# A change to a kernel

A Trainium2 kernel in Tile. Each change is traced through the code before it is run; then its result is given, and at the end why.

## The inputs

From the reference program:

~~~python
D_MODEL = 1024
BATCH = 1
SEQ = 1024
DEPTH = 1
HEAD_DIM = 64
SSM_WIDTH = 3 * D_MODEL // 8
FFT_WIDTH = D_MODEL // 4
ATT_WIDTH = D_MODEL - SSM_WIDTH - FFT_WIDTH
SSM_GROUP = 16
SSM_GROUPS = SSM_WIDTH // SSM_GROUP
SSM_STATE = 64
FFT_HEADS = FFT_WIDTH // HEAD_DIM
N_Q_HEADS = ATT_WIDTH // HEAD_DIM
N_KV_HEADS = 2
GQA_GROUP = N_Q_HEADS // N_KV_HEADS
KV_WIDTH = N_KV_HEADS * HEAD_DIM
IN_WIDTH = SSM_WIDTH + FFT_WIDTH + ATT_WIDTH + 2 * KV_WIDTH
WINDOW = 128
BLOCK = 128
KV_SPAN = 3 * BLOCK
D_FF = ((8 * D_MODEL // 3 + 255) // 256) * 256
DT_MIN = 1e-3
DT_MAX = 1e-1
RMS_EPS = 1e-6
NEG_INF = -1e30
N_ATT_HEADS = 8
ATT_HEAD_DIM = 64
ATT_WIDTH_2 = N_ATT_HEADS * ATT_HEAD_DIM
KV_LATENT = 128
IDX_HEADS = 4
IDX_DIM = 64
TOPK_MAX = 256
Q_BLOCK = 128
N_MLP_GROUPS = 8
MLP_GROUP_DIM = 64
MLP_WIDTH = N_MLP_GROUPS * MLP_GROUP_DIM
CHUNK = 128
MIX_WIDTH = ATT_WIDTH_2 + MLP_WIDTH
D_FF_2 = 2816
DEEPNORM_ALPHA = float((2 * DEPTH) ** 0.25)
LN_EPS = 1e-5
def setup_inputs(seed=0):
    out = dict(first_inputs(seed))
    for name, value in second_inputs(seed + 1).items():
        if name != "x":
            out[name + "_2"] = value
    return out
def setup_inputs(seed=0):
    import zlib
    import numpy as np
    out = dict(_drawn_inputs(seed))
    spreads = {}
    factors = {'lam_re': 6.665, 'kv_norm_g_2': 2.704}
    for name, (base, spread) in spreads.items():
        noise = np.random.default_rng([zlib.crc32(name.encode()), seed]).standard_normal(out[name].shape)
        drawn = base * np.exp(spread * noise) if base else spread * noise
        out[name] = __import__('jax').numpy.asarray(drawn.astype(out[name].dtype))
    for name, factor in factors.items():
        out[name] = (out[name] * factor).astype(out[name].dtype)
    return out
~~~

## The kernel

This version passes the check below. Parts that the changes do not touch are left out, as marked.

~~~python
from contextlib import ExitStack
import numpy as np
import concourse.bass as bass
import concourse.tile as tile
from concourse import mybir
F32 = mybir.dt.float32
F32R = mybir.dt.float32r
I32 = mybir.dt.int32
AF = mybir.ActivationFunctionType
OP = mybir.AluOpType
AX = mybir.AxisListType.X
S = 1024
D = 1024
KT = 8
NF = 22
FF = 2816
ALPHA = float(2.0 ** 0.25)
LN_EPS = 1e-5
RMS_EPS = 1e-6
class Kern:
    def __init__(self, tc, A, C, out, ctx):
        self.tc, self.nc, self.A, self.C, self.out = tc, tc.nc, A, C, out
        self.cst = ctx.enter_context(tc.tile_pool(name="cst", bufs=1))
        self.xt = ctx.enter_context(tc.tile_pool(name="xt", bufs=1))
        self.accp = ctx.enter_context(tc.tile_pool(name="accp", bufs=1))
# ... lines 26 to 29 left out
        self.xh = self.xt.tile([128, KT, S], F32R, name="xh")
        self.xl = self.xt.tile([128, KT, S], F32R, name="xl")
        self.acc = self.accp.tile([128, 8, 1024], F32, name="acc")
        self.ident = self.cst.tile([128, 128], F32, name="ident")
        self.nc.sync.dma_start(out=self.ident, in_=C["ident"])
    def bankA(self, shape, dt=F32):
        return self.psA.tile(shape, dt, name="bA", tag="bA")
    def bankB(self, shape, dt=F32):
        return self.psB.tile(shape, dt, name="bB", tag="bB")
    def copy(self, out, in_, scale=None):
        if scale is None:
            self.nc.scalar.activation(out=out, in_=in_, func=AF.Copy)
        else:
            self.nc.scalar.activation(out=out, in_=in_, func=AF.Copy, scale=scale)
    def tt(self, out, a, b, op):
        self.nc.vector.tensor_tensor(out=out, in0=a, in1=b, op=op)
    def ts(self, out, a, s1, op0, s2=None, op1=None):
        if op1 is None:
            self.nc.vector.tensor_scalar(out=out, in0=a, scalar1=s1, scalar2=None, op0=op0)
        else:
            self.nc.vector.tensor_scalar(out=out, in0=a, scalar1=s1, scalar2=s2, op0=op0, op1=op1)
    def stt(self, out, a, s, b, op0, op1):
        self.nc.vector.scalar_tensor_tensor(out=out, in0=a, scalar=s, in1=b, op0=op0, op1=op1)
    def split(self, hi, lo, src):
        self.copy(hi, src)
        self.tt(lo, src, hi.bitcast(F32), OP.subtract)
    def mm3(self, out, wh, wl, xh, xl, start, stop):
        mm = self.nc.tensor.matmul
        mm(out, lhsT=wh, rhs=xh, start=start, stop=False)
        mm(out, lhsT=wh, rhs=xl, start=False, stop=False)
        mm(out, lhsT=wl, rhs=xh, start=False, stop=stop)
    def acc_tile(self, t, n=None):
        a = self.acc[:, t, :]
        return a if n is None else a.rearrange("p (n d) -> p n d", n=n)
    def raw(self, shape):
        return self.wp.tile(list(shape), F32, name="wr", tag="wr", bufs=3)
    def load_cols(self, w, c0, n=256):
        r = self.raw([128, KT, n])
        self.nc.sync.dma_start(out=r, in_=w[:, c0:c0 + n].rearrange("(k p) c -> p k c", p=128))
        return r
    def load_rows(self, w, r0, n=2):
        r = self.raw([128, n, 1024])
        self.nc.sync.dma_start(out=r, in_=w[r0:r0 + n * 128, :].rearrange("(k p) c -> p k c", p=128))
        return r
    def wsplit(self, src, shape):
        h = self.wp.tile(list(shape), F32R, name="wh", tag="wh", bufs=4)
# ... lines 76 to 83 stand in the diff
        for _ in range(3):
            self.tt(t, y, v, OP.mult)
            self.tt(t, t, y, OP.mult)
# ... lines 87 to 96 stand in the diff
                ps = self.bankB([128, 512])
                for j in range(2):
                    (gh, gl), (h, l) = gs[j], ws[j]
                    nc.tensor.matmul(ps, lhsT=gh[:, tk], rhs=h[:, cols], start=j == 0, stop=False)
                    nc.tensor.matmul(ps, lhsT=gh[:, tk], rhs=l[:, cols], start=False, stop=False)
                    nc.tensor.matmul(ps, lhsT=gl[:, tk], rhs=h[:, cols], start=False, stop=j == 1)
                if first:
                    self.copy(acc[:, t, cols], ps)
                else:
# ... lines 106 to 187 stand in the diff
        self.ones = cst.tile([128, 128], F32, name="ones")
        nc.vector.memset(self.ones, 1.0)
        parts = [("c", 8), ("b_ada", 48), ("g_pre_mix", 8), ("g_pre_ffn", 8), ("ln1_g_2", 8), ("ln1_b_2", 8),
                 ("ln2_g_2", 8), ("ln2_b_2", 8), ("g_post_mix", 8), ("g_post_ffn", 8)]
        self.col_at, n = {}, 0
        self.cols = cst.tile([128, 120], F32, name="cols")
        with self.tc.tile_pool(name="sv", bufs=1) as pool:
            rows = pool.tile([120, 128], F32, name="rows")
            for name, m in parts:
                nc.scalar.dma_start(out=rows[n:n + m, :], in_=A[name][0].rearrange("(r p) -> r p", p=128))
# ... lines 198 to 200 left out
            nc.tensor.transpose(ps, rows, self.ident[:120, :120])
            self.copy(self.cols, ps)
    def col(self, name, k, n=1):
        at = self.col_at[name] + k
        return self.cols[:, at:at + n]
    def mod_part(self, j, pool):
        a = pool.tile([128, 1024], F32, name="modp", tag="modp", bufs=1)
        for k in range(0, KT, 2):
            r = self.raw([128, 2, 1024])
            self.nc.sync.dma_start(out=r, in_=self.A["w_ada"][0, k * 128:(k + 2) * 128, j * 1024:(j + 1) * 1024]
                                   .rearrange("(k p) c -> p k c", p=128))
            for i in range(2):
                cc = self.col("c", k + i)
                if k + i == 0:
                    self.ts(a, r[:, i, :], cc, OP.mult)
                else:
                    self.stt(a, r[:, i, :], cc, a, OP.mult, OP.add)
        return a
    def mod_cols(self, j, out, pool):
        a = self.mod_part(j, pool)
        ps = self.bankB([128, 8])
# ... lines 222 to 224 left out
        self.tt(out, ps, self.col("b_ada", 8 * j, 8), OP.add)
    def mod_rows(self, j, gain, pool):
        g = pool.tile([128, 8], F32, name="mcol", tag="mcol")
        self.mod_cols(j, g, pool)
        self.tt(g, g, self.col(gain, 0, 8), OP.mult)
        ps = self.bankB([8, 128])
# ... lines 231 to 236 left out
    def to_xt(self, xs, pair, xh, xl, pool, scale=None, bias=None, n=KT, at=0):
        nc = self.nc
        tk = slice(pair * 256, pair * 256 + 256)
        for k in range(0, n, 2):
            d = slice(at + k, at + k + 2)
            ps = self.bankB([128, 2, 256])
            for i in range(2):
                for t in range(2):
                    nc.tensor.transpose(ps[:, i, t * 128:(t + 1) * 128], xs[t][:, (k + i) * 128:(k + i + 1) * 128],
                                        self.ident)
            if scale is None:
# ... lines 248 to 256 stand in the diff
    def ssm_params(self, pool):
        nc, A, tc = self.nc, self.A, self.tc
        tt, ts, stt = self.tt, self.ts, self.stt
        N = 24
        self.Bb = pool.tile([128, 2, N, 16], F32, name="Bb")
        self.PW = pool.tile([128, 2, 9, N], F32, name="PW")
        self.BK = pool.tile([128, 2, 7, N], F32, name="BK")
        self.rho = pool.tile([128, N], F32, name="rho")
        self.Ct = pool.tile([128, 2, 12, 16], F32, name="Ct")
        self.dsk = pool.tile([32, 12, 16], F32, name="dsk")
        with tc.tile_pool(name="sp", bufs=1) as tp:
# ... lines 268 to 271 left out
            rows = tmp(shape=(N, 3, 128))
            ld = tmp(shape=(N, 2))
            nc.scalar.dma_start(out=rows[:, 0, :], in_=A["lam_re"][0].rearrange("d (g h) p -> (d g) (h p)", h=2))
            nc.scalar.dma_start(out=rows[:, 1, :], in_=A["lam_im"][0].rearrange("d (g h) p -> (d g) (h p)", h=2))
            nc.scalar.dma_start(out=ld, in_=A["log_dt"][0].rearrange("d (g h) -> (d g) h", h=2))
            nc.vector.tensor_copy(out=rows[:, 2, :].rearrange("n (h p) -> n h p", h=2),
                                  in_=ld[:, :, None].to_broadcast([N, 2, 64]))
            ps = self.bankB([128, 3, N])
            for i in range(3):
                nc.tensor.transpose(ps[:, i, :], rows[:, i, :], self.ident[:N, :N])
# ... lines 282 to 285 left out
            for i, nm in enumerate(("b_re", "b_im")):
                nc.scalar.dma_start(out=Braw[:, i], in_=A[nm][0].rearrange("d (g h) p c -> (h p) (d g) c", h=2))
            Crow = tmp(shape=(96, 2, 2, 128))
            for i, nm in enumerate(("c_re", "c_im")):
# ... lines 290 to 292 left out
            for h in range(2):
                nc.scalar.dma_start(out=self.dsk[h * 16:h * 16 + 16], in_=A["d_skip"].rearrange(
                    "o (g h c) -> o h g c", h=2, c=16)[:, h].to_broadcast([16, 12, 16]))
            m16 = tmp(shape=(32, 16))
            nc.scalar.dma_start(out=m16, in_=self.C["m16"])
            tt(self.dsk, self.dsk, m16[:, None, :].to_broadcast([32, 12, 16]), OP.mult)
# ... lines 299 to 304 left out
            def exp(out, x):
# ... lines 306 to 310 left out
                stt(r, k, -0.693359375, r, OP.mult, OP.add)
                stt(r, k, 2.12194440054690583e-4, r, OP.mult, OP.add)
                ts(p, r, 1.0 / 5040, OP.mult)
                for c in (1.0 / 720, 1.0 / 120, 1.0 / 24, 1.0 / 6, 0.5, 1.0):
                    stt(p, p, c, r, OP.add, OP.mult)
# ... lines 316 to 326 left out
            t, n, r, r2, sn, cs, b0, b1, q0 = (tmp() for _ in range(9))
# ... lines 328 to 330 left out
            stt(r, n, -1.5703125, th, OP.mult, OP.add)
            stt(r, n, -4.837512969970703e-4, r, OP.mult, OP.add)
            stt(r, n, -7.54978995489188e-8, r, OP.mult, OP.add)
            tt(r2, r, r, OP.mult)
            ts(sn, r2, 2.7557313707070068e-06, OP.mult)
            for c in (-0.00019841269841201856, 0.008333333333331650, -0.16666666666666666):
                stt(sn, sn, c, r2, OP.add, OP.mult)
            stt(sn, sn, 1.0, r, OP.add, OP.mult)
            ts(cs, r2, 2.48015872888517045e-05, OP.mult)
            for c in (-0.00138888888873056412, 0.0416666666666666019, -0.5):
                stt(cs, cs, c, r2, OP.add, OP.mult)
# ... lines 342 to 411 left out
    def ssm_weights(self, b, pool, E):
        nc = self.nc
        q0 = 4 * b
        def tt(o, a, c, op):
            E.tensor_tensor(out=o, in0=a, in1=c, op=op)
# ... lines 417 to 422 left out
        uv = pool.tile([128, 2, 8, 64], F32, name="suv", tag="tmp")
        u, v = uv[:, 0], uv[:, 1]
        ri_t = pool.tile([128, 2112], F32, name="prep", tag="RI")
        w2 = ri_t[:, 0:576].rearrange("p (q e c) -> p q e c", q=4, e=9)
# ... lines 427 to 503 left out
    def ssm_u(self, b, ps, pool):
        nc = self.nc
        up = pool.tile([128, 8, 128], F32, name="up", tag="up")
# ... lines 507 to 511 left out
        nc, tt = self.nc, self.tt
# ... lines 513 to 577 left out
        ps = self.bankA([128, 8, 128])
# ... lines 579 to 595 left out
    def fft_weights(self, pool, sc):
        nc, C = self.nc, self.C
        cw = pool.tile([128, 2, 2, 128], F32, name="cw")
# ... lines 599 to 603 left out
        ps = self.bankB([128, 2, 2, 64])
# ... lines 605 to 612 left out
        nc, C, tt = self.nc, self.C, self.tt
# ... lines 614 to 638 left out
        ps = self.bankB([1, 256])
# ... lines 640 to 659 left out
    def window(self, qT, kz, v, ch, cl, pool):
        nc, A, C = self.nc, self.A, self.C
# ... lines 662 to 667 left out
        for n in range(8):
            kb = [m for m in (n - 1, n, n + 1) if 0 <= m < 8]
            W = 128 * len(kb)
            off = (kb[0] - n + 1) * 128
            P = [self.wp.tile([128, 2, 384], F32, name="P", tag=tg, bufs=4) for tg in ("wh", "wl", "wh")]
            st = pool.tile([128, 5, 6], F32, name="st", tag="st", bufs=2)
            for h in range(6):
# ... lines 675 to 678 left out
                bias = ba[:, h, off:off + W] if h < 5 else bb[:, off:off + W]
# ... lines 680 to 707 left out
    def proj(self, unit, xh, xl):
        h, l = unit
        ps = self.bankA([128, 2, 512])
        for half in range(2):
            c = slice(half * 512, half * 512 + 512)
            for k in range(KT):
                self.mm3(ps[:, half, :], h[:, k, :], l[:, k, :], xh[:, k, c], xl[:, k, c], k == 0, k == KT - 1)
        return ps
    def flat(self, ps):
        return ps.rearrange("p a n -> p (a n)")
    def mixer1(self):
        tc, nc, A, C, cst = self.tc, self.nc, self.A, self.C, self.cst
        xh, xl = self.xh, self.xl
        p1 = tc.tile_pool(name="p1", bufs=1)
        with p1 as pp:
            gs = cst.tile([128, 8], F32, name="gs_m")
            sh = cst.tile([128, 8], F32, name="sh_m")
            xs = []
            with tc.tile_pool(name="n1", bufs=1) as pool:
                for t in range(8):
                    a = self.acc_tile(t)
                    nc.sync.dma_start(out=a, in_=A["x"][0, t * 128:(t + 1) * 128, :])
                    xs.append(a)
                self.mod_cols(0, sh, pool)
                self.mod_cols(1, gs, pool)
                self.stt(gs, gs, 1.0, self.col("g_pre_mix", 0, 8), OP.add, OP.mult)
                self.first_norm(xs, range(8), pool)
                for pair in range(4):
                    self.to_xt(xs[2 * pair:2 * pair + 2], pair, xh, xl, pool, gs, sh)
            self.ssm_params(pp)
            w = A["w_in"][0]
            def unit(r, j):
                return self.wsplit(r[:, :, j * 128:(j + 1) * 128], [128, KT, 128])
# ... lines 741 to 745 left out
            with tc.tile_pool(name="ssm", bufs=1) as pool:
                Ud = []
                r = self.load_cols(w, 0)
                Ud.append(self.ssm_u(0, self.proj(unit(r, 0), xh, xl), pool))
                Ud.append(self.ssm_u(1, self.proj(unit(r, 1), xh, xl), pool))
                r = self.load_cols(w, 256)
                Ud.append(self.ssm_u(2, self.proj(unit(r, 0), xh, xl), pool))
                W = self.ssm_weights(0, pool, nc.vector)
                self.ssm_scan(0, Ud[0], W, pool, yT[0])
                self.copy(fT[0], self.flat(self.proj(unit(r, 1), xh, xl)))
                r = self.load_cols(w, 512, 128)
                self.copy(fT[1], self.flat(self.proj(unit(r, 0), xh, xl)))
                r = self.load_cols(w, 1024)
                ps = self.flat(self.proj(unit(r, 0), xh, xl))
                for i in range(2):
                    a, z = slice(i * 64, i * 64 + 64), slice(64 - i * 64, 128 - i * 64)
                    self.copy(kz[i][a], ps[a])
                    nc.gpsimd.memset(kz[i][z], 0.0)
                ps = self.flat(self.proj(unit(r, 1), xh, xl))
                vt = pool.tile([128, 1024], F32, name="vt", tag="up")
                self.copy(vt, ps)
                ps = self.bankA([128, 8, 128])
# ... lines 768 to 770 left out
                ra, rb = self.load_cols(w, 640, 192), self.load_cols(w, 832, 192)
                for j in range(3):
                    h = self.wp.tile([128, KT, 128], F32R, name="wh", tag="wh", bufs=4)
                    l = self.wp.tile([128, KT, 128], F32R, name="wl", tag="wl", bufs=4)
                    for i, rr in enumerate((ra, rb)):
                        c = slice(i * 64, i * 64 + 64)
                        self.split(h[:, :, c], l[:, :, c], rr[:, :, j * 64:j * 64 + 64])
                    self.copy(qT[j], self.flat(self.proj((h, l), xh, xl)), scale=0.125)
                ch, cl = xh, xl
                yT[1] = None
                with tc.tile_pool(name="fft", bufs=1) as fp:
                    sc = self.raw([128, 1668])
                    cw = self.fft_weights(fp, sc)
                    self.fft(fT, cw, ch, cl, sc)
                for b in (1, 2):
                    yT[b] = self.acc_tile(4 + b)
                    W = self.ssm_weights(b, pool, nc.vector)
                    self.ssm_scan(b, Ud[b], W, pool, yT[b])
            with tc.tile_pool(name="att", bufs=1) as pool:
                self.window(qT, kz, v, ch, cl, pool)
                self.ssm_glu(yT, ch, cl, pool)
    def first_norm(self, xs, ts_, pool, n=4):
        ts_ = list(ts_)
        for a in range(0, len(ts_), n):
            g = ts_[a:a + n]
            ss = pool.tile([128, len(g)], F32, name="ss", tag="ss", bufs=2)
            for i, t in enumerate(g):
                junk = self.bankA([128, 1024])
                self.sumsq(ss[:, i:i + 1], xs[t], junk)
            self.ts(ss, ss, 1.0 / D, OP.mult, RMS_EPS, OP.add)
# ... lines 801 to 807 stand in the diff
        self.ts(ss, ss, 1.0 / D, OP.mult, RMS_EPS, OP.add)
        r = self.rsqrt(pool, ss, 1, tag)
        self.stt(junk, y, r[:, 0:1], gt, OP.mult, OP.mult)
        self.tt(out, junk, x, OP.add)
    def mixer1_out(self):
        tc, nc, A = self.tc, self.nc, self.A
        ch, cl = self.xh, self.xl
        w = A["w_out"][0]
        self.x1d = self.dram.tile([S, D], F32, name="x1d")
        with tc.tile_pool(name="wo", bufs=1) as pool:
            gs = self.cst.tile([128, 8], F32, name="gs_f")
            sh = self.cst.tile([128, 8], F32, name="sh_f")
            with tc.tile_pool(name="md", bufs=1) as mp:
                row = self.mod_rows(2, "g_post_mix", mp)
                self.mod_cols(3, sh, mp)
                self.mod_cols(4, gs, mp)
                self.stt(gs, gs, 1.0, self.col("g_pre_ffn", 0, 8), OP.add, OP.mult)
            W = []
            for k in range(0, KT, 2):
                r = self.raw([128, 2, 1024])
# ... lines 828 to 835 left out
                for i in range(2):
                    if k + i < 4:
                        W.append(self.wsplit(r[:, i, :], [128, 1024]))
                    else:
                        h = pool.tile([128, 1024], F32R, name=f"oh{k + i}")
                        l = pool.tile([128, 1024], F32R, name=f"ol{k + i}")
                        self.split(h, l, r[:, i, :])
                        W.append((h, l))
            gt = self.raw([128, 1024])
            nc.gpsimd.dma_start(out=gt, in_=row.to_broadcast([128, 1024]))
            xs = []
            for t in range(8):
                x = self.acc_tile(t)
                nc.sync.dma_start(out=x, in_=A["x"][0, t * 128:(t + 1) * 128, :])
                tk = slice(t * 128, (t + 1) * 128)
                ps = self.bankA([128, 2, 512])
                for half in range(2):
                    c = slice(half * 512, half * 512 + 512)
                    for i, k in enumerate((3, 4, 5, 6, 7, 0, 1, 2)):
                        h, l = W[k]
                        nc.tensor.matmul(ps[:, half, :], lhsT=ch[:, k, tk], rhs=h[:, c], start=i == 0, stop=False)
                        nc.tensor.matmul(ps[:, half, :], lhsT=ch[:, k, tk], rhs=l[:, c], start=False, stop=False)
                        nc.tensor.matmul(ps[:, half, :], lhsT=cl[:, k, tk], rhs=h[:, c], start=False, stop=i == 7)
                self.residual(self.flat(ps), gt, x, x, pool, "r1", 2)
                nc.gpsimd.dma_start(out=self.x1d[tk, :], in_=x)
                xs.append(x)
                if t % 2:
                    self.first_norm2(xs[t - 1:t + 1], pool)
                    self.to_xt(xs[t - 1:t + 1], t // 2, ch, cl, pool, gs, sh)
    def first_norm2(self, xs, pool):
        ss = pool.tile([128, len(xs)], F32, name="ss2", tag="ss2", bufs=2)
        for i, x in enumerate(xs):
            junk = self.t4(pool, 2)
            self.sumsq(ss[:, i:i + 1], x, junk)
        self.ts(ss, ss, 1.0 / D, OP.mult, RMS_EPS, OP.add)
        r = self.rsqrt(pool, ss, len(xs), "fn2")
        for i, x in enumerate(xs):
            self.ts(x, x, r[:, i:i + 1], OP.mult)
    def ffn1(self):
        tc, nc, A = self.tc, self.nc, self.A
        xh, xl, acc = self.xh, self.xl, self.acc
        wu = A["w_up"][0]
        with tc.tile_pool(name="ffc", bufs=1) as pool:
            cw = pool.tile([128, 176], F32, name="cw")
            rows = pool.tile([88, 2, 128], F32, name="cwr")
            for i in range(4):
                src = A["conv_w"][0, i] if i < 3 else A["conv_b"][0]
                nc.scalar.dma_start(out=rows[(i % 2) * 44:(i % 2) * 44 + 44, i // 2, :],
                                    in_=src.rearrange("(r p) -> r p", p=128))
            ps = self.bankB([128, 2, 88])
# ... lines 886 to 910 stand in the diff
                if t == 0:
# ... lines 912 to 918 stand in the diff
                pair.append(x)
# ... lines 920 to 926 stand in the diff
        w = A["w_in_2"][0]
        tt, ts, stt, copy = self.tt, self.ts, self.stt, self.copy
        off = {}
        n = 0
        for b in range(2, 8):
            off[b] = n
            n += (b + 1) * 128
        with tc.tile_pool(name="p2", bufs=1) as p2:
            cc = self.raw([128, 2048])
            cn, cT = cc[:, :1024].rearrange("p (t c) -> p t c", t=8), cc[:, 1024:]
# ... lines 937 to 939 left out
            with tc.tile_pool(name="p3", bufs=1) as p3:
# ... lines 941 to 943 left out
                t4 = [p3.tile([128, 1024], F32, name=f"q{i}", tag=f"q{i}") for i in range(4)]
                r = self.load_cols(w, 896, 68)
                h = self.wp.tile([128, KT, 128], F32R, name="wh", tag="wh", bufs=4)
                l = self.wp.tile([128, KT, 128], F32R, name="wl", tag="wl", bufs=4)
                nc.gpsimd.memset(h[:, :, 68:].bitcast(F32), 0.0)
                nc.gpsimd.memset(l[:, :, 68:].bitcast(F32), 0.0)
                self.split(h[:, :, :68], l[:, :, :68], r)
                kw = self.acc_tile(7)
                copy(kw, self.flat(self.proj((h, l), xh, xl)))
                kz = [t4[2], t4[3]]
# ... lines 954 to 957 left out
                ps = self.bankA([128, 8, 128])
                for t in range(8):
                    nc.tensor.transpose(ps[:, t, :], kw[:, t * 128:(t + 1) * 128], ident)
                copy(wi, ps[:, :, 64:68], scale=0.5)
                r = self.load_cols(w, 640, 256)
                for j in range(2):
                    copy(t4[j], self.flat(self.proj(self.wsplit(r[:, :, j * 128:(j + 1) * 128], [128, KT, 128]),
                                                    xh, xl)))
                for b in range(2, 8):
                    W = (b + 1) * 128
                    s = sc[:, off[b]:off[b] + W]
                    for hd in range(4):
                        ps = self.bankA([128, 1024])
                        for a in range(0, W, 512):
                            e = min(W, a + 512)
                            nc.tensor.matmul(ps[:, a:e], lhsT=t4[hd // 2][:, b * 128:(b + 1) * 128],
                                             rhs=kz[hd % 2][:, a:e], start=True, stop=True)
                        rl = p3.tile([128, 1024], F32, name="rl", tag="rl", bufs=2)
                        nc.scalar.activation(out=rl[:, :W], in_=ps[:, :W], func=AF.Relu, scale=0.125)
                        if hd == 0:
                            ts(s, rl[:, :W], wi[:, b, 0:1], OP.mult)
                        else:
                            stt(s, rl[:, :W], wi[:, b, hd:hd + 1], s, OP.mult, OP.add)
                r = self.load_cols(w, 512, 128)
                ct = self.acc_tile(6)
                copy(ct, self.flat(self.proj(self.wsplit(r, [128, KT, 128]), xh, xl)))
                ps = self.bankA([128, 8, 128])
# ... lines 985 to 987 left out
                nc.gpsimd.dma_start(out=kvg, in_=A["kv_norm_g_2"].to_broadcast([128, 128]))
# ... lines 989 to 993 left out
                ts(ss, ss, 1.0 / 128, OP.mult, LN_EPS, OP.add)
                rr = self.rsqrt(p2, ss, 8, "c")
                tt(cn, cn, rr[:, :, None].to_broadcast([128, 8, 128]), OP.mult)
                tt(cn, cn, kvg[:, None, :].to_broadcast([128, 8, 128]), OP.mult)
                ps = self.bankA([128, 8, 128])
# ... lines 999 to 1002 left out
                for q in range(4):
                    r = self.load_cols(w, 964 + 256 * q, 256)
                    ws = [self.wsplit(r[:, 4 * i:4 * i + 4, :], [128, 4, 256]) for i in range(2)]
                    for t in range(8):
                        tk = slice(t * 128, (t + 1) * 128)
                        ps = self.bankB([128, 256])
                        for k in range(KT):
                            hh, ll = ws[k // 4][0][:, k % 4, :], ws[k // 4][1][:, k % 4, :]
                            self.mm3(ps, xh[:, k, tk], xl[:, k, tk], hh, ll, k == 0, k == KT - 1)
                        nc.scalar.activation(out=acc[:, t, q * 256:(q + 1) * 256], in_=ps, func=AF.Gelu_apprx_tanh)
                for j2 in range(2):
                    r = self.load_cols(w, 256 * j2, 256)
                    for j in range(2):
                        copy(t4[2 * j2 + j], self.flat(self.proj(self.wsplit(
# ... lines 1017 to 1037 left out
    def topk(self, sc, off, caus, pool):
        nc = self.nc
        tt, ts, stt = self.tt, self.ts, self.stt
# ... lines 1041 to 1043 left out
        keep = caus[:, 2, :]
# ... lines 1045 to 1082 left out
        one = self.ones[:, 0:1]
        for i, b in enumerate(B):
            W = (b + 1) * 128
# ... lines 1086 to 1093 left out
    def gmlp(self, pool):
        nc, A, C, acc = self.nc, self.A, self.C, self.acc
# ... lines 1096 to 1106 left out
        ps = self.bankA([128, 8, 128])
        for i in range(8):
            nc.tensor.transpose(ps[:, i, :], wr[:, i, :], self.ident)
        self.tt(wsT, ps, tri[:, None, :].to_broadcast([128, 8, 128]), OP.mult)
        bs = pool.tile([128, 8], F32, name="bs")
        ps = self.bankB([128, 8])
        nc.tensor.transpose(ps, br, self.ident[:8, :8])
        self.copy(bs, ps)
        mv = pool.tile([128, 8, 2], F32, name="gmv")
        for t in range(8):
            st = pool.tile([128, 6], F32, name="gst", tag="gst", bufs=2)
            nc.vector.bn_stats(out=st, in_=acc[:, t, 512:])
            nc.vector.bn_aggr(out=mv[:, t, :], in_=st)
        v = pool.tile([128, 8], F32, name="gv")
        self.ts(v, mv[:, :, 1], LN_EPS, OP.add)
        r = self.rsqrt(pool, v, 8, "g")
        for t in range(8):
            x = acc[:, t, 512:]
            self.ts(x, x, mv[:, t, 0:1], OP.subtract, r[:, t:t + 1], OP.mult)
            nc.gpsimd.tensor_tensor(out=x, in0=x, in1=g, op=OP.mult)
            nc.gpsimd.tensor_tensor(out=x, in0=x, in1=b, op=OP.add)
        for i in range(8):
            ps = self.bankB([128, 8, 64])
            c = slice(i * 64, i * 64 + 64)
            for t in range(8):
                nc.tensor.matmul(ps[:, t, :], lhsT=wsT[:, i, :], rhs=acc[:, t, 512 + i * 64:576 + i * 64],
                                 start=True, stop=True)
            self.stt(acc[:, :, c], ps, bs[:, i:i + 1], acc[:, :, c], OP.add, OP.mult)
        for p in range(4):
            self.to_xt([acc[:, 2 * p, :], acc[:, 2 * p + 1, :]], p, self.xh, self.xl, None, n=4, at=4)
    def sparse(self, sc, off, caus, cn, cT, wuv, pool):
        nc, acc, xh, xl = self.nc, self.acc, self.xh, self.xl
        for b in range(8):
            W = (b + 1) * 128
            tk = slice(b * 128, (b + 1) * 128)
            po = self.bankB([128, 4, 128])
            for hh in range(2):
                P = [self.wp.tile([128, 1024], F32, name="P", tag=("wh", "wl")[hd % 2], bufs=4) for hd in range(4)]
                st = pool.tile([128, 4, 4], F32, name="sst", tag="sst", bufs=2)
                for i in range(4):
                    hd = 4 * hh + i
                    ps = self.bankA([128, 1024])
                    for a in range(0, W, 512):
                        e = min(W, a + 512)
                        nc.tensor.matmul(ps[:, a:e], lhsT=acc[:, hd, tk], rhs=cT[:, a:e], start=True, stop=True)
                    if b < 2:
                        bias = caus[:, 1 - b:2, :].rearrange("p a b -> p (a b)")
                    else:
                        bias = sc[:, off[b]:off[b] + W]
                    nc.vector.tensor_tensor_reduce(out=P[i][:, :W], in0=ps[:, :W], in1=bias, scale=1.0,
                                                   scalar=-3.0e38, op0=OP.add, op1=OP.max,
                                                   accum_out=st[:, 0, i:i + 1])
                self.ts(st[:, 1, :], st[:, 0, :], -1.0, OP.mult)
                for i in range(4):
                    p = P[i][:, :W]
                    nc.scalar.activation(out=p, in_=p, func=AF.Exp, bias=st[:, 1, i:i + 1],
                                         accum_out=st[:, 2, i:i + 1])
                nc.vector.reciprocal(out=st[:, 3, :], in_=st[:, 2, :])
                for i in range(4):
                    p = P[i][:, :W]
                    self.ts(p, p, st[:, 3, i:i + 1], OP.mult)
# ... lines 1168 to 1178 left out
                for i in range(4):
                    hd = 4 * hh + i
                    r = slice((hd % 2) * 64, (hd % 2) * 64 + 64)
                    nc.tensor.matmul(po[r, hd // 2, :], lhsT=wuv[:, hd, :], rhs=ol[:, i, :], start=True, stop=True)
            self.split(xh[:, 0:4, tk], xl[:, 0:4, tk], po)
    def mixer2_out(self):
        tc, nc, A = self.tc, self.nc, self.A
        xh, xl, acc = self.xh, self.xl, self.acc
        w = A["w_out_2"][0]
        with tc.tile_pool(name="wo2", bufs=1) as pool:
            W = []
            for k in range(0, KT, 2):
                r = self.load_rows(w, k * 128)
                for i in range(2):
                    if k + i < 4:
                        W.append(self.wsplit(r[:, i, :], [128, 1024]))
                    else:
                        h = pool.tile([128, 1024], F32R, name=f"oh{k + i}")
# ... lines 1197 to 1202 stand in the diff
                nc.sync.dma_start(out=acc[:, t, :], in_=self.x2d[tk, :])
                ps = self.bankA([128, 2, 512])
                for half in range(2):
                    c = slice(half * 512, half * 512 + 512)
                    for k in range(KT):
                        h, l = W[k]
# ... lines 1209 to 1215 stand in the diff
        self.small_vectors()
        self.mixer1()
# ... lines 1218 to 1227 stand in the diff
    ang = 2 * np.pi * ((i[:, None] * i[None, :]) % 1024) / 1024
    h = np.arange(64)
    ah = 2 * np.pi * ((h[:, None] * h[None, :]) % 64) / 64
    dfth = np.zeros((128, 2, 128))
    for a, fn in enumerate((np.cos, np.sin)):
        for b in range(2):
            dfth[b * 64:b * 64 + 64, a, b * 64:b * 64 + 64] = fn(ah) / 256
    alt = np.ones((128, 516))
    alt[:, :512] = (-1.0) ** i
    alt[:, 512:514] = ((-1.0) ** np.arange(128))[:, None]
# ... lines 1238 to 1255 left out
_INS = [
    "x", "c", "w_ada", "b_ada", "g_pre_mix", "g_post_mix", "g_pre_ffn", "g_post_ffn", "w_in", "lam_re", "lam_im",
    "log_dt", "b_re", "b_im", "c_re", "c_im", "d_skip", "w_glu", "w_fft", "sink", "w_out", "w_up", "conv_w", "conv_b",
    "w_down", "ffn1_w1_2", "ffn1_w3_2", "ffn1_w2_2", "ln1_g_2", "ln1_b_2", "w_in_2", "kv_norm_g_2", "w_uk_2",
    "w_uv_2", "gmlp_ln_g_2", "gmlp_ln_b_2", "gmlp_ws_2", "gmlp_bs_2", "w_out_2", "ln2_g_2", "ln2_b_2", "ffn2_w1_2",
    "ffn2_w3_2", "ffn2_w2_2", "ln3_g_2", "ln3_b_2",
]
def kernel(**inputs):
# ... lines 1264 to 1268 left out
    A = {n: nc.dram_tensor("in_" + n, a.shape, F32, kind="ExternalInput").ap() for n, a in arrays.items()}
    C = {n: nc.dram_tensor("const_" + n, a.shape, F32, kind="ExternalInput").ap() for n, a in consts.items()}
# ... lines 1271 to 1278 left out
~~~

## The check

Each version is built for the chip and then run in the instruction-level simulator with its race detector on. The run must end, and the outputs must be finite and agree with the reference within bounds. A version can fail by a data race, a semaphore race, a deadlock, NaN or inf, wrong values, a read of memory that it has not written, or a refusal by the build. The simulator fills memory that was never written with NaN and refuses most reads of bytes that still belong to an earlier tile. Tile gives a tile its slot at its first write; tiles of one tag take their slots in the order in which the code first writes them, while other ready work may be reordered; a deadlock over slots is found when the kernel is built.

## Change 1, to the kernel above

~~~diff
--- before.py
+++ after.py
@@ -76,8 +76,9 @@
         l = self.wp.tile(list(shape), F32R, name="wl", tag="wl", bufs=4)
         self.split(h, l, src)
         return h, l
-    def rsqrt(self, pool, v, n, tag):
-        y = pool.tile([128, n], F32, name="rs_y", tag=tag + "y", bufs=2)
+    def rsqrt(self, pool, v, n, tag, y=None):
+        if y is None:
+            y = pool.tile([128, n], F32, name="rs_y", tag=tag + "y", bufs=2)
         t = pool.tile([128, n], F32, name="rs_t", tag=tag + "t", bufs=2)
         self.ts(t.bitcast(I32), v.bitcast(I32), 1, OP.logical_shift_right)
         self.ts(y.bitcast(I32), t.bitcast(I32), -1.0, OP.mult, float(0x5f3759df), OP.add)
@@ -87,10 +88,9 @@
             self.ts(t, t, -0.5, OP.mult, 1.5, OP.add)
             self.tt(y, y, t, OP.mult)
         return y
-    def down(self, f0, gs, raw, first, after):
+    def down(self, gs, ws, first, after, tiles=range(8)):
         nc, acc = self.nc, self.acc
-        ws = [self.wsplit(raw[:, j, :], [128, 1024]) for j in range(2)]
-        for t in range(8):
+        for t in tiles:
             tk = slice(t * 128, (t + 1) * 128)
             for half in range(2):
                 cols = slice(half * 512, half * 512 + 512)
@@ -106,82 +106,106 @@
                     self.tt(acc[:, t, cols], acc[:, t, cols], ps, OP.add)
             if after:
                 after(t)
-    def ffn(self, up, loads, w2, first, after):
+    def ffn(self, up, loads, w2, first, after, cut, early=None):
+        def w2s(rd):
+            return [self.wsplit(rd[:, j, :], [128, 1024]) for j in range(2)]
         pend = None
         for f in range(0, NF, 2):
             r = loads(f)
             rd = self.load_rows(w2, f * 128)
-            g0 = up(f, *r)
+            u0 = up(f, *r)
+            for step in u0[1]:
+                step()
             if pend:
-                self.down(*pend, first and pend[0] == 0, None)
-            g1 = up(f + 1, *r)
-            pend = (f, (g0, g1), rd)
-        self.down(*pend, False, after)
+                self.down(pend[0], w2s(pend[1]), first and f == 2, None)
+            elif early:
+                early()
+            u1 = up(f + 1, *r)
+            gs = (u0[0], u1[0])
+            if f + 2 < NF:
+                for step in u1[1]:
+                    step()
+            else:
+                ws = None
+                for step, tiles in zip(u1[1], (range(cut), range(cut, 8))):
+                    step()
+                    ws = ws or w2s(rd)
+                    self.down(gs, ws, False, after, tiles)
+            pend = (gs, rd)
     def gparts(self, pool):
         return (pool.tile([128, S], F32R, name="gh", tag="gh", bufs=3),
                 pool.tile([128, S], F32R, name="gl", tag="gl", bufs=3))
     def t4(self, pool, bufs):
         return pool.tile([128, 1024], F32, name="t4", tag="t4", bufs=bufs)
-    def swiglu(self, w1, w3, w2, ln, last, keep=2.0 * ALPHA, spill=None):
+    def swiglu(self, w1, w3, w2, ln, last, spill=None, early=None):
         tc, nc = self.tc, self.nc
         xh, xl = self.xh, self.xl
         with tc.tile_pool(name="ff", bufs=1) as pool:
             def up(f, r1, r3):
                 j = f % 2
-                u1 = self.wsplit(r1[:, :, j * 128:(j + 1) * 128], [128, KT, 128])
-                u3 = self.wsplit(r3[:, :, j * 128:(j + 1) * 128], [128, KT, 128])
+                us = []
                 gh, gl = self.gparts(pool)
-                for half in range(2):
+                def step(half):
+                    if not us:
+                        us.extend(self.wsplit(r[:, :, j * 128:(j + 1) * 128], [128, KT, 128]) for r in (r1, r3))
                     cols = slice(half * 512, half * 512 + 512)
                     ps = self.bankA([128, 2, 512])
-                    for i, (h, l) in enumerate((u1, u3)):
+                    for i, (h, l) in enumerate(us):
                         for k in range(KT):
                             self.mm3(ps[:, i, :], h[:, k, :], l[:, k, :], xh[:, k, cols], xl[:, k, cols],
                                      k == 0, k == KT - 1)
-                    g = self.t4(pool, 4)
+                    g = self.t4(pool, 5)
                     nc.scalar.activation(out=g[:, :512], in_=ps[:, 0, :], func=AF.Silu)
                     self.tt(g[:, 512:], g[:, :512], ps[:, 1, :], OP.mult)
                     self.split(gh[:, cols], gl[:, cols], g[:, 512:])
-                return gh, gl
-            tail = self.ln_tail(pool, ln, 4.0 * LN_EPS, last, keep, spill)
-            self.ffn(up, lambda f: (self.load_cols(w1, f * 128), self.load_cols(w3, f * 128)), w2, False, tail)
-    def ln_tail(self, pool, ln, eps, last, keep=2.0 * ALPHA, spill=None):
+                return (gh, gl), (lambda: step(0), lambda: step(1))
+            tail = self.ln_tail(pool, ln, 4.0 * LN_EPS, last)
+            self.ffn(up, lambda f: (self.load_cols(w1, f * 128), self.load_cols(w3, f * 128)), w2, False, tail, 4,
+                     early)
+            if spill is not None:
+                for t in range(8):
+                    nc.gpsimd.dma_start(out=spill[t * 128:(t + 1) * 128, :], in_=self.acc[:, t, :])
+    def ln_rows(self, ln, scale=1.0):
+        rows = self.raw([128, 2, 1024])
+        for i in range(2):
+            self.nc.gpsimd.dma_start(out=rows[:, i, :], in_=self.A[ln[i]].to_broadcast([128, 1024]))
+        if scale != 1.0:
+            self.copy(rows, rows, scale=scale)
+        return rows[:, 0, :], rows[:, 1, :]
+    def ln_apply(self, out, t, g, b):
+        z = self.acc[:, t, :]
+        self.stt(out, z, self.mv[:, t, 0:1], g, OP.subtract, OP.mult)
+        self.stt(out, out, self.rstd[:, t:t + 1], b, OP.mult, OP.add)
+    def ln_tail(self, pool, ln, eps, last):
         nc, acc = self.nc, self.acc
         gb = []
+        self.mv = self.cst.tile([128, 8, 2], F32, name="mv", tag="mv", bufs=2)
+        self.rstd = self.cst.tile([128, 8], F32, name="rstd", tag="rstd", bufs=2)
+        mv, rstd = self.mv, self.rstd
         def after(t):
+            st = pool.tile([128, 2, 6], F32, name="bst", tag="bst", bufs=2)
+            for h in range(2):
+                nc.vector.bn_stats(out=st[:, h, :], in_=acc[:, t, h * 512:h * 512 + 512])
+            nc.vector.bn_aggr(out=mv[:, t, :], in_=st.rearrange("p a b -> p (a b)"))
             if t % 2 == 0:
                 return
-            if not gb:
-                rows = self.raw([128, 2, 1024])
-                for i in range(2):
-                    nc.gpsimd.dma_start(out=rows[:, i, :], in_=self.A[ln[i]].to_broadcast([128, 1024]))
-                if not last and keep != 1.0:
-                    self.copy(rows, rows, scale=keep)
-                gb.append(rows)
-            g, b = gb[0][:, 0, :], gb[0][:, 1, :]
-            mv = pool.tile([128, 2, 2], F32, name="mv", tag="mv", bufs=2)
-            for i in range(2):
-                st = pool.tile([128, 2, 6], F32, name="bst", tag="bst", bufs=2)
-                for h in range(2):
-                    nc.vector.bn_stats(out=st[:, h, :], in_=acc[:, t - 1 + i, h * 512:h * 512 + 512])
-                nc.vector.bn_aggr(out=mv[:, i, :], in_=st.rearrange("p a b -> p (a b)"))
+            if last and not gb:
+                gb.extend(self.ln_rows(ln))
             v = pool.tile([128, 2], F32, name="lnv", tag="lnv", bufs=2)
-            self.ts(v, mv[:, :, 1], eps, OP.add)
-            r = self.rsqrt(pool, v, 2, "ln")
+            self.ts(v, mv[:, t - 1:t + 1, 1], eps, OP.add)
+            self.rsqrt(pool, v, 2, "ln", rstd[:, t - 1:t + 1])
+            if last:
+                for i in (t - 1, t):
+                    o = self.t4(pool, 5)
+                    self.ln_apply(o, i, *gb)
+                    nc.sync.dma_start(out=self.out[0, i * 128:(i + 1) * 128, :], in_=o)
+                return
             xs = []
-            for i in range(2):
-                x = self.t4(pool, 4)
-                self.ts(x, acc[:, t - 1 + i, :], mv[:, i, 0:1], OP.subtract, r[:, i:i + 1], OP.mult)
+            for i in (t - 1, t):
+                x = self.t4(pool, 5)
+                self.ts(x, acc[:, i, :], mv[:, i, 0:1], OP.subtract, rstd[:, i:i + 1], OP.mult)
                 xs.append(x)
-            if not last:
-                self.to_xt(xs, t // 2, self.xh, self.xl, pool, self.col(ln[0], 0, 8), self.col(ln[1], 0, 8))
-            for i in range(2):
-                o = acc[:, t - 1 + i, :]
-                nc.gpsimd.tensor_tensor(out=o, in0=xs[i], in1=g, op=OP.mult)
-                nc.gpsimd.tensor_tensor(out=o, in0=o, in1=b, op=OP.add)
-                dst = self.out[0] if last else spill
-                if dst is not None:
-                    nc.sync.dma_start(out=dst[(t - 1 + i) * 128:(t + i) * 128, :], in_=o)
+            self.to_xt(xs, t // 2, self.xh, self.xl, pool, self.col(ln[0], 0, 8), self.col(ln[1], 0, 8))
         return after
     def small_vectors(self):
         nc, A, cst = self.nc, self.A, self.cst
@@ -248,9 +272,9 @@
                 self.split(xh[:, d, tk], xl[:, d, tk], ps)
             else:
                 hf = pool.tile([128, 2, 256], F32, name="hf", tag="hf", bufs=2)
-                for i in range(2):
-                    nc.scalar.activation(out=hf[:, i, :], in_=ps[:, i, :], func=AF.Identity,
-                                         scale=scale[:, k + i:k + i + 1], bias=bias[:, k + i:k + i + 1])
+                nc.scalar.activation(out=hf[:, 0, :], in_=ps[:, 0, :], func=AF.Identity, scale=scale[:, k:k + 1],
+                                     bias=bias[:, k:k + 1])
+                self.ts(hf[:, 1, :], ps[:, 1, :], scale[:, k + 1:k + 2], OP.mult, bias[:, k + 1:k + 2], OP.add)
                 self.split(xh[:, d, tk], xl[:, d, tk], hf)
     def sumsq(self, out, x, junk):
         self.nc.scalar.activation(out=junk, in_=x, func=AF.Square, accum_out=out)
@@ -801,7 +825,7 @@
             r = self.rsqrt(pool, ss, len(g), "fn")
             for i, t in enumerate(g):
                 self.ts(xs[t], xs[t], r[:, i:i + 1], OP.mult)
-    def residual(self, y, gt, x, out, pool, tag, bufs=4):
+    def residual(self, y, gt, x, out, pool, tag, bufs=5):
         ss = pool.tile([128, 1], F32, name="rss", tag=tag + "s", bufs=2)
         junk = self.t4(pool, bufs)
         self.sumsq(ss, y, junk)
@@ -886,25 +910,52 @@
             for i in range(2):
                 nc.tensor.transpose(ps[:, i, :], rows[:, i, :], self.ident[:88, :88])
             self.copy(cw, ps.rearrange("p a b -> p (a b)"))
-            def conv(ps, j):
-                ps = self.flat(ps)
-                u = self.t4(pool, 4)
-                nc.scalar.activation(out=u, in_=ps, func=AF.Identity, scale=cw[:, 44 + j:45 + j],
+            def conv(u, ps, j, a, e):
+                nc.scalar.activation(out=u[:, a:e], in_=ps[:, a:e], func=AF.Identity, scale=cw[:, 44 + j:45 + j],
                                      bias=cw[:, 132 + j:133 + j])
-                self.stt(u[:, 1:], ps[:, :1023], cw[:, j:j + 1], u[:, 1:], OP.mult, OP.add)
-                self.stt(u[:, :1023], ps[:, 1:], cw[:, 88 + j:89 + j], u[:, :1023], OP.mult, OP.add)
-                return u
+                b = max(a, 1)
+                self.stt(u[:, b:e], ps[:, b - 1:e - 1], cw[:, j:j + 1], u[:, b:e], OP.mult, OP.add)
+                self.stt(u[:, b - 1:e - 1], ps[:, b:e], cw[:, 88 + j:89 + j], u[:, b - 1:e - 1], OP.mult, OP.add)
             def up(f, rg, rv):
                 j = (f % 2) * 128
-                ug = self.wsplit(rg[:, :, j:j + 128], [128, KT, 128])
-                uv = self.wsplit(rv[:, :, j:j + 128], [128, KT, 128])
-                g = conv(self.proj(ug, xh, xl), f)
-                nc.scalar.activation(out=g, in_=g, func=AF.Gelu_apprx_tanh)
-                v = conv(self.proj(uv, xh, xl), NF + f)
-                self.tt(g, g, v, OP.mult)
                 gh, gl = self.gparts(pool)
-                self.split(gh, gl, g)
-                return gh, gl
+                us, ps, uv = [], [], []
+                def mm(i, half):
+                    c = slice(half * 512, half * 512 + 512)
+                    h, l = us[i]
+                    for k in range(KT):
+                        self.mm3(ps[i][:, half, :], h[:, k, :], l[:, k, :], xh[:, k, c], xl[:, k, c], k == 0,
+                                 k == KT - 1)
+                def glu(a, e):
+                    g, v = uv
+                    nc.scalar.activation(out=g[:, a:e], in_=g[:, a:e], func=AF.Gelu_apprx_tanh)
+                    self.tt(g[:, a:e], g[:, a:e], v[:, a:e], OP.mult)
+                    self.split(gh[:, a:e], gl[:, a:e], g[:, a:e])
+                def begin():
+                    us.extend(self.wsplit(r[:, :, j:j + 128], [128, KT, 128]) for r in (rg, rv))
+                def whole():
+                    begin()
+                    for i, c in enumerate((f, NF + f)):
+                        ps.append(self.bankA([128, 2, 512]))
+                        mm(i, 0)
+                        mm(i, 1)
+                        uv.append(self.t4(pool, 5))
+                        conv(uv[i], self.flat(ps[i]), c, 0, 1024)
+                    glu(0, 1024)
+                def one():
+                    begin()
+                    for i, c in enumerate((f, NF + f)):
+                        ps.append(self.bankA([128, 2, 512]))
+                        mm(i, 0)
+                        uv.append(self.t4(pool, 5))
+                        conv(uv[i], self.flat(ps[i]), c, 0, 512)
+                    glu(0, 384)
+                def two():
+                    for i, c in enumerate((f, NF + f)):
+                        mm(i, 1)
+                        conv(uv[i], self.flat(ps[i]), c, 512, 1024)
+                    glu(384, 1024)
+                return (gh, gl), ((one, two) if f == NF - 1 else (whole,))
             gt = []
             pair = []
             def tail(t):
@@ -912,7 +963,7 @@
                     row = self.mod_rows(5, "g_post_ffn", pool)
                     gt.append(self.raw([128, 1024]))
                     nc.gpsimd.dma_start(out=gt[0], in_=row.to_broadcast([128, 1024]))
-                x = self.t4(pool, 4)
+                x = self.t4(pool, 5)
                 nc.gpsimd.dma_start(out=x, in_=self.x1d[t * 128:(t + 1) * 128, :])
                 self.residual(acc[:, t, :], gt[0], x, x, pool, "r2")
                 self.copy(acc[:, t, :], x, scale=2.0 * ALPHA)
@@ -920,7 +971,7 @@
                 if t % 2:
                     self.to_xt(pair[-2:], t // 2, xh, xl, pool)
             self.ffn(up, lambda f: (self.load_cols(wu, f * 128), self.load_cols(wu, FF + f * 128)), A["w_down"][0],
-                     True, tail)
+                     True, tail, 3)
     def mixer2(self):
         tc, nc, A, C = self.tc, self.nc, self.A, self.C
         xh, xl, acc, ident = self.xh, self.xl, self.acc, self.ident
@@ -1197,6 +1248,8 @@
                         l = pool.tile([128, 1024], F32R, name=f"ol{k + i}")
                         self.split(h, l, r[:, i, :])
                         W.append((h, l))
+            mv, rstd = self.mv, self.rstd
+            g1, b1 = self.ln_rows(("ln1_g_2", "ln1_b_2"), ALPHA)
             tail = self.ln_tail(pool, ("ln2_g_2", "ln2_b_2"), LN_EPS, False)
             for t in range(8):
                 tk = slice(t * 128, (t + 1) * 128)
@@ -1209,7 +1262,10 @@
                         nc.tensor.matmul(ps[:, half, :], lhsT=xh[:, k, tk], rhs=h[:, c], start=k == 0, stop=False)
                         nc.tensor.matmul(ps[:, half, :], lhsT=xh[:, k, tk], rhs=l[:, c], start=False, stop=False)
                         nc.tensor.matmul(ps[:, half, :], lhsT=xl[:, k, tk], rhs=h[:, c], start=False, stop=k == 7)
-                self.tt(acc[:, t, :], acc[:, t, :], self.flat(ps), OP.add)
+                z = acc[:, t, :]
+                self.stt(z, z, mv[:, t, 0:1], g1, OP.subtract, OP.mult)
+                self.stt(z, z, rstd[:, t:t + 1], b1, OP.mult, OP.add)
+                self.tt(z, z, self.flat(ps), OP.add)
                 tail(t)
     def run(self):
         A = self.A
@@ -1218,10 +1274,15 @@
         self.mixer1_out()
         self.ffn1()
         self.x2d = self.dram.tile([S, D], F32, name="x2d")
-        self.swiglu(A["ffn1_w1_2"][0], A["ffn1_w3_2"][0], A["ffn1_w2_2"][0], ("ln1_g_2", "ln1_b_2"), False, ALPHA,
-                    self.x2d)
+        self.swiglu(A["ffn1_w1_2"][0], A["ffn1_w3_2"][0], A["ffn1_w2_2"][0], ("ln1_g_2", "ln1_b_2"), False,
+                    spill=self.x2d)
         self.mixer2()
-        self.swiglu(A["ffn2_w1_2"][0], A["ffn2_w3_2"][0], A["ffn2_w2_2"][0], ("ln3_g_2", "ln3_b_2"), True)
+        def early():
+            g, b = self.ln_rows(("ln2_g_2", "ln2_b_2"), 2.0 * ALPHA)
+            for t in range(8):
+                self.ln_apply(self.acc[:, t, :], t, g, b)
+        self.swiglu(A["ffn2_w1_2"][0], A["ffn2_w3_2"][0], A["ffn2_w2_2"][0], ("ln3_g_2", "ln3_b_2"), True,
+                    early=early)
 def constants():
     f = np.float32
     i = np.arange(512)
~~~

### Trace

1. Hunks in order:
 - `rsqrt` takes an optional destination `y`.
 - `down` takes ready `gs, ws` and a tile range.
 - `ffn` takes `cut` and `early`; `up` now returns tiles and steps. Tags wr, wh, wl.
 - `swiglu` splits its work into two half steps; t4 goes from 4 to 5 slots; the spill moves to the end.
 - `ln_rows`, `ln_apply` and a new `ln_tail` put `self.mv` and `self.rstd` in `cst`, tags mv and rstd, bufs=2.
 - `to_xt` moves one of two affines to the Vector engine; `residual` default becomes 5.
 - ffn1 `conv`/`up` gain `whole`, `one`, `two`; cut is 3.
 - `mixer2_out` saves `mv, rstd` and applies the first LN itself.
 - `run` defines `early` and passes it to the second `swiglu`.

2. `rsqrt` with `rstd[:, t - 1:t + 1]`: shapes are [128,2] for `v`, `t` and `y`. `y` is written by the `ts` from `t` before any read. The integer view of a 4-byte F32 slice keeps its alignment. Closed.

3. `ffn` trips. f=0: `pend` is None, so `early` runs if given; `u1` follows; pend = (gs, rd). f=2: `down(..., first and f == 2)`, which is the first group, so ffn1 overwrites `acc` there and adds later. f=20: `f + 2 < NF` is 22 < 22, false, so pend from f=18 has been consumed after u0, and the last group runs in two parts. With cut 4: step 0 fills columns 0 to 511, tiles 0 to 3 read columns 0 to 511. With cut 3, `glu(0, 384)` serves tiles 0 to 2. `ws = ws or w2s(rd)` splits once. All groups are summed once.

4. Does the half convolution lose or double a tap? `one`: a=0, e=512, b=1: u[1:512] takes ps[0:511], u[0:511] takes ps[1:512]. `two`: a=512, b=512: u[512:1024] takes ps[511:1023], u[511:1023] takes ps[512:1024]. Column 511 gets its right tap in `two`, before `glu(384, 1024)`. Column 383 needs ps up to 384, present after `one`. Each tap occurs once, and the results match the old whole form.

5. Slots at f=21 of ffn1: wh holds two from `us` and two from `ws`, which is 4 of 4, and `two` still reads `us`. No further wh is asked for in between: `tail` takes raw, t4, bankB and small tiles, none of them tagged wh. t4 holds g and v; tail(0) to tail(2) add x and a junk tile, with x0 and x1 freed by `to_xt` at t=1 and x2 kept until t=3, so at most g, v, x, x, junk are live: five. Both `ps` tiles stay across the two steps; the count of `psA` is in lines left out, and `down`, `mod_rows` and `to_xt` take bankB. Nothing printed blocks this.

6. `to_xt`: the Vector op reads one PSUM input with [128,1] scalars and writes an SBUF F32 half; the Scalar engine reads the other half of the same bank. The Trainium skill's PSUM page says two engines reading one bank at once collide. Tile's bank-level dependency tracking serializes two engines on the same bank within one tensor. Closed.

7. `early` and tag wr, bufs=3. At f=0 the slots hold r1, r3 and rd, and `ln_rows` asks for a fourth. Could this be a cycle? r1 and r3 are last read by the splits in `u1`'s step 0, which depend on free wh/wl slots (u0's two plus two), not on `acc` or on `rows`. Those splits are other ready work and may be placed ahead, freeing a slot for `rows`. The next wr tile, f=2's load, comes after `rows` in tag order. No cycle follows.

8. Statistics in the first `swiglu`: `ln_tail` makes mv tile M1 and rstd tile R1; `after(t)` writes `mv[:, t, :]` for every t and `rstd` for pairs, t = 1, 3, 5, 7. `mixer2_out` reads `mv, rstd = self.mv, self.rstd` before `ln_tail`, so it holds M1 and R1 while `self.mv` becomes M2. The spill stores raw `acc`, which is reloaded and normalised with M1, R1 and ALPHA-scaled g, b. `after` of `mixer2_out` writes M2, R2. This is consistent.

9. Second `swiglu`: which statistics does `early` read? The order in its body is
 `tail = self.ln_tail(pool, ln, 4.0 * LN_EPS, last)`
 then `self.ffn(..., 4, early)`. `ln_tail` runs `self.mv = self.cst.tile([128, 8, 2], ...)` and `self.rstd = ...` at the call, not inside `after`, so `self.mv` is now M3 and `self.rstd` is R3. `early` runs in `ffn` at f=0 and calls `self.ln_apply(self.acc[:, t, :], t, g, b)`, which reads `self.mv[:, t, 0:1]` and `self.rstd[:, t:t + 1]`: M3 and R3 by name. The closure in `run` saves neither M2 nor R2.

10. Who writes M3 before that? Its only writer is `bn_aggr(out=mv[:, t, :])` in `after(t)`, called from `down` with `after` only at f=20. R3's only writer is `rsqrt` there. At f=0, for t=0, the first `stt` subtracts a scalar from M3 column 0, unwritten. A tile gets its slot at its first write, which is later; the bytes under this name are either never written or, with two slots, belong to an earlier tile such as M1. The values wanted, M2 and R2, are in other tiles. Every schedule meets this, for t = 0 to 7.

11. Remaining place: the final `after` with `last` uses `ln_apply` after pair statistics exist in M3/R3, and `out` stores come from t4 tiles. Sound in itself.

12. Weighing: the half steps, slots and spill close. The read of M3 and R3 in `early` before any write is certain on every schedule. It should show as a refused read of unwritten or foreign bytes, ahead of NaN, wrong values or a builder complaint about the same access.

Verdict before the run: it reads memory that it has not written, or goes out of bounds (chance of passing: 4 in 100).

### Result

The version was refused by the build.

~~~text
ValueError: Not enough space for pool "wo2" with 56.25 kb per partition, max_allocated=0 in MemoryType.SB. There was 54.0625 kb per partition left
  Pool allocated at kernel.py:1239
  line 1334, in kernel: with ExitStack() as ctx:
~~~

## Trying a fix

The build cannot place "wo2": it asks for 56.25 KiB per partition and 54.0625 is left. Its printed tiles account for that: `oh`/`ol` 4 to 7 take 32, `t4` takes 5 x 4 = 20, `hf` takes 4, and `bst`, `lnv` and the `rsqrt` temporary likely pad to 0.25. The change raised `t4` from 4 to 5 slots in the shared `ln_tail`, for the half-step code of the other pools. In `mixer2_out` only a pair of `x` tiles uses it, so four slots suffice and shrink the pool to 52.25. `ff` and `ffc` keep five. Steps 9 and 10 also find a fault behind this one: `early` reads statistics rebound by the last `ln_tail`. They must be saved after `mixer2()` and handed to `ln_apply`.

~~~diff
--- before.py
+++ after.py
@@ -173,9 +173,10 @@
             self.copy(rows, rows, scale=scale)
         return rows[:, 0, :], rows[:, 1, :]
-    def ln_apply(self, out, t, g, b):
+    def ln_apply(self, out, t, g, b, stats=None):
         z = self.acc[:, t, :]
-        self.stt(out, z, self.mv[:, t, 0:1], g, OP.subtract, OP.mult)
-        self.stt(out, out, self.rstd[:, t:t + 1], b, OP.mult, OP.add)
-    def ln_tail(self, pool, ln, eps, last):
+        mv, rstd = stats or (self.mv, self.rstd)
+        self.stt(out, z, mv[:, t, 0:1], g, OP.subtract, OP.mult)
+        self.stt(out, out, rstd[:, t:t + 1], b, OP.mult, OP.add)
+    def ln_tail(self, pool, ln, eps, last, bufs=5):
         nc, acc = self.nc, self.acc
         gb = []
@@ -203,5 +204,5 @@
             xs = []
             for i in (t - 1, t):
-                x = self.t4(pool, 5)
+                x = self.t4(pool, bufs)
                 self.ts(x, acc[:, i, :], mv[:, i, 0:1], OP.subtract, rstd[:, i:i + 1], OP.mult)
                 xs.append(x)
@@ -1251,5 +1252,5 @@
             mv, rstd = self.mv, self.rstd
             g1, b1 = self.ln_rows(("ln1_g_2", "ln1_b_2"), ALPHA)
-            tail = self.ln_tail(pool, ("ln2_g_2", "ln2_b_2"), LN_EPS, False)
+            tail = self.ln_tail(pool, ("ln2_g_2", "ln2_b_2"), LN_EPS, False, 4)
             for t in range(8):
                 tk = slice(t * 128, (t + 1) * 128)
@@ -1278,8 +1279,9 @@
                     spill=self.x2d)
         self.mixer2()
+        stats = self.mv, self.rstd
         def early():
             g, b = self.ln_rows(("ln2_g_2", "ln2_b_2"), 2.0 * ALPHA)
             for t in range(8):
-                self.ln_apply(self.acc[:, t, :], t, g, b)
+                self.ln_apply(self.acc[:, t, :], t, g, b, stats)
         self.swiglu(A["ffn2_w1_2"][0], A["ffn2_w3_2"][0], A["ffn2_w2_2"][0], ("ln3_g_2", "ln3_b_2"), True,
                     early=early)
~~~

The pool falls by 4 KiB to 52.25, under 54.0625, with two pairs of `x` tiles still able to overlap. `early` now reads the second statistics pair; the third can take the first pair's slot, whose last readers are in `mixer2_out`. Residual risks are the fourth `wr` request at f=0, the PSUM slots in left-out lines, and a further fault hidden by the refused build. The recounted orders look sound, so passing is likelier than not. Chance of passing: 82 in 100.

The patched version passed the check.

The run confirms that the patched version builds and passes in the simulator; it was not run on a chip. The patch cures the space fault, and gives up only the fifth `t4` slot in `wo2`, which the kernel before the change did not have either. The saved statistics were not run alone, so that hunk is not proven separately. `o = self.t4(pool, 5)` should also take `bufs`, for a `last` call that passes another count.

## Why change 1 failed

The rule that decides the case comes from the message: a pool must fit whole into the bytes left where it opens. `ln_tail` takes its `t4` tiles from the pool passed to it, so the slot count written inside it for `t4` is charged to every pool that uses it. Before the change its four slots kept `mixer2_out` within the space. The new `mv` and `rstd` slots in `cst` take 192 bytes, too little to decide the case.

On a chip. The build refuses this version, so no program exists and nothing reaches a chip.

The trace in hindsight. Step 1 noted "t4 goes from 4 to 5 slots" only under `swiglu`, and step 5 counted slots for ffn1 alone. No step added up the space of `wo2`, where `tail = self.ln_tail(pool, ("ln2_g_2", "ln2_b_2"), LN_EPS, False)` brings the fifth slot. Step 11 then named the final `after` as the only remaining place, and step 12 said that the slots close; both fail for `wo2`.

The printed lines bound it. `xh`, `xl` and `acc` take 96 KiB; tags wr, wh and wl take 24 + 16 + 16 KiB. The Trainium skill's SBUF page gives about 208 KiB usable, so 56 KiB remain before `cst`, whose printed tiles take 1824 bytes. That leaves at most 54.22 KiB, less than the demand.

Steps 9 and 10 rightly name a second fault, which no run showed, since the build stopped first; step 12 was wrong to expect it ahead of any builder complaint. The patched version lacks it: `stats = self.mv, self.rstd` is taken before the second `swiglu`.

To carry over. When a change raises a slot count inside a helper that receives its pool as an argument, add up the bytes of every pool passed to it, against the space left where that pool opens.
